# A change to a kernel

A Trainium2 kernel in raw Bass for eight cores. Each change is traced through the code before it is run; then its result is given, and at the end why.

## The inputs

From the reference program:

~~~python
D_MODEL = 1024
BATCH = 8
SEQ = 2048
DEPTH = 2
DEC_BATCH = 128
DEC_SEQ = 4
PAST_LEN = 16384
PAGE_SIZE = 128
N_MIXERS = 2
N_RET_LAYERS = (DEPTH + 1) // 2
N_SWA_LAYERS = DEPTH // 2
RET_HEADS = 4
RET_DK = 256
RET_DV = 512
RET_CHUNK = 128
SWA_Q_HEADS = 16
SWA_KV_HEADS = 4
SWA_GROUP = SWA_Q_HEADS // SWA_KV_HEADS
SWA_HEAD_DIM = 64
WINDOW = 128
SWA_BLOCK = 128
ROPE_THETA = 10000.0
D_FF = -(-8 * D_MODEL // (3 * 256)) * 256
EPS = 1e-6
kernel_name = "retnet_swa_sink_hybrid_step"
F32 = jnp.float32
def setup_inputs(seed: int = 0) -> dict:
    key = jax.random.key(seed)
    ks = jax.random.split(key, 16)
    nrm = lambda k, shape, scale: jax.random.normal(k, shape, F32) * scale
    ret_in_w = 2 * RET_HEADS * RET_DK + 2 * RET_HEADS * RET_DV
    swa_in_w = (SWA_Q_HEADS + 2 * SWA_KV_HEADS) * SWA_HEAD_DIM
    buf = min(WINDOW, PAST_LEN)
    return {
        "x_prompt": nrm(ks[0], (BATCH, SEQ, D_MODEL), 1.0),
        "x_sample": nrm(ks[1], (DEC_BATCH, DEC_SEQ, D_MODEL), 1.0),
        "state_ret": nrm(ks[2], (N_RET_LAYERS, DEC_BATCH, RET_HEADS, RET_DK, RET_DV), 0.3),
        "cache_swa_k": nrm(ks[3], (N_SWA_LAYERS, DEC_BATCH, buf, SWA_KV_HEADS, SWA_HEAD_DIM), 1.0),
        "cache_swa_v": nrm(ks[4], (N_SWA_LAYERS, DEC_BATCH, buf, SWA_KV_HEADS, SWA_HEAD_DIM), 1.0),
        "norm_mix": 1.0 + nrm(ks[5], (DEPTH, D_MODEL), 0.02),
        "norm_ffn": 1.0 + nrm(ks[6], (DEPTH, D_MODEL), 0.02),
        "w_ret_in": nrm(ks[7], (N_RET_LAYERS, D_MODEL, ret_in_w), D_MODEL ** -0.5),
        "w_ret_out": nrm(ks[8], (N_RET_LAYERS, RET_HEADS * RET_DV, D_MODEL), (RET_HEADS * RET_DV) ** -0.5),
        "w_swa_in": nrm(ks[9], (N_SWA_LAYERS, D_MODEL, swa_in_w), D_MODEL ** -0.5),
        "w_swa_out": nrm(ks[10], (N_SWA_LAYERS, SWA_Q_HEADS * SWA_HEAD_DIM, D_MODEL), (SWA_Q_HEADS * SWA_HEAD_DIM) ** -0.5),
        "swa_q_norm": 1.0 + nrm(ks[11], (N_SWA_LAYERS, SWA_HEAD_DIM), 0.02),
        "swa_k_norm": 1.0 + nrm(ks[12], (N_SWA_LAYERS, SWA_HEAD_DIM), 0.02),
        "swa_sinks": nrm(ks[13], (N_SWA_LAYERS, SWA_Q_HEADS), 1.0),
        "w_ffn_in": nrm(ks[14], (DEPTH, D_MODEL, 2 * D_FF), D_MODEL ** -0.5),
        "w_ffn_out": nrm(ks[15], (DEPTH, D_FF, D_MODEL), D_FF ** -0.5),
    }
~~~

## The kernel

This version passes the check below. Parts that the changes do not touch are left out, as marked.

~~~python
from contextlib import ExitStack
import itertools
import numpy as np
import concourse.bass as bass
import concourse.mybir as mybir
from concourse.bass_utils import run_bass_kernel_spmd
F32 = mybir.dt.float32
BF16 = mybir.dt.bfloat16
AF = mybir.ActivationFunctionType
ALU = mybir.AluOpType
AX = mybir.AxisListType
ENGS = ("pe", "act", "dve", "pool", "sp")
D = 1024
SEQ = 2048
NT = 16
NS = 64
NB = 16
TS = 4
PAST = 16384
RH, RDK, RDV = 4, 256, 512
QH, KVH, HD = 16, 4, 64
DFF = 2816
NU = DFF // 128
EPS = 1e-6
TOKS = SEQ + NS
LOOK = {"pe": 48, "act": 32, "dve": 32, "pool": 24, "sp": 24}
WINDOW = {"pe": 4000, "act": 4000, "dve": 4000, "pool": 4000, "sp": 1500}
LAT = {"pe": 0.28, "act": 0.12, "dve": 0.12, "pool": 0.15, "sp": 0.1}
SAME = {"pe": 0.0, "act": 0.06, "dve": 0.06, "pool": 0.1, "sp": 0.0}
TBL_PEN = 120
# ... lines 31 to 37 stand in the diff
    def __init__(self, eng, emit):
        self.eng = eng
        self.emit = emit
        self.deps = []
        self.idx = -1
        self.sig = False
        self.sigcnt = 0
        self.slot = None
# ... lines 46 to 70 left out
class PV:
# ... lines 72 to 79 left out
    def rearrange(self, pat, **kw):
        f = self.fn
        return PV(self.vb, lambda b: f(b).rearrange(pat, **kw))
    def unsqueeze(self, d):
        f = self.fn
        return PV(self.vb, lambda b: f(b).unsqueeze(d))
    def broadcast_to(self, shp):
        f = self.fn
        return PV(self.vb, lambda b: f(b).broadcast_to(shp))
# ... lines 89 to 92 left out
class Prog:
# ... lines 94 to 96 left out
        self.last_w = {}
        self.readers = {}
        self.slot_cnt = {}
        self.stack = ExitStack()
# ... lines 101 to 108 left out
    def sbuf(self, name, shape, dtype):
        return self.stack.enter_context(self.nc.sbuf_tensor(name, list(shape), dtype))
    def psum(self, name, shape, dtype):
        return self.stack.enter_context(self.nc.psum_tensor(name, list(shape), dtype))
# ... lines 113 to 115 left out
    def _first_touch(self, k, deps):
        n = self._name(k)
        ks = self.keys_of.setdefault(n, set())
# ... lines 119 to 132 left out
    def _track(self, op, reads, writes):
        deps = op.deps
# ... lines 135 to 153 left out
    def op(self, eng, emit, reads=(), writes=(), after=(), dur=0.3, tbl=None):
# ... lines 155 to 161 left out
        vs = {}
# ... lines 163 to 171 left out
    def dma(self, eng, out, in_, slot, reads=(), writes=(), new_gen=True, after=(), **kw):
        def emit(e, out=out, in_=in_, kw=kw):
            return e.dma_start(out=out, in_=in_, **kw)
        o = Op(eng, emit)
        o.is_dma = True
        self.nseq += 1
        o.seq = self.nseq
        o.prio = self.nseq + self.bias
        nb = 4
        for d_ in out.shape:
            nb *= d_
        o.nbytes = nb
        o.idx = len(self.ops[eng])
        self.ops[eng].append(o)
        o.deps.extend(after)
        c = self.slot_cnt.get(slot, 0)
        if new_gen:
            o.pre_slot_wait = c
        o.slot = slot
        o.cnt = c + 1
        self.slot_cnt[slot] = c + 1
        self._track(o, reads, writes)
        return o
# ... lines 195 to 221 left out
    def schedule(self):
# ... lines 223 to 228 left out
        for o in sorted(allops, key=lambda x: x.seq):
# ... lines 230 to 239 left out
            for d in ds.values():
                succ[id(d)].append((o, o.is_dma and d.is_dma and d in extra and d not in o.deps and o.pre_slot_wait == 0))
# ... lines 242 to 280 left out
        def decide(e):
# ... lines 282 to 294 left out
            for p, sq, i in few:
# ... lines 296 to 322 left out
                key = (q, k2, sq)
# ... lines 324 to 328 left out
        while done < total:
# ... lines 330 to 392 left out
            for s_, issue_only in succ[id(o)]:
                k = id(s_)
                tt = st + 0.1 if issue_only else (fin if s_.eng != e or o.is_dma else t_eng[e] + SAME[e])
# ... lines 396 to 407 left out
    def build(self, resched=True):
# ... lines 409 to 415 left out
        while moved:
            moved = False
            for e in ENGS:
                ops = self.ops[e]
                kn = known[e]
                while ptr[e] < len(ops):
# ... lines 422 to 445 left out
                    for k, v in sorted(need.items(), key=lambda kv: -(via[kv[0]].seq if kv[0] in via else 0)):
# ... lines 447 to 449 left out
                        o.waits.append((k, v))
                        if k[0] == "eng":
                            self.ops[k[1]][v].sig = True
                            src = self.ops[k[1]][v].know
                        else:
                            src = via[k].know if k in via else None
# ... lines 456 to 475 left out
        for e in ENGS:
            self.sems[e] = self.stack.enter_context(nc.semaphore("s_" + e))
        for s in self.slot_cnt:
            self.slot_sems[s] = self.stack.enter_context(nc.semaphore("d_" + str(s)))
# ... lines 480 to 516 left out
def build_consts():
# ... lines 518 to 531 left out
    qrow = np.zeros((RH, 128 + NS), np.float32)
    tt = np.tile(np.arange(TS, dtype=np.float32), NB)
# ... lines 534 to 537 left out
    kcol = np.zeros((128, 2 * RH), np.float32)
# ... lines 539 to 546 left out
    sdec = np.zeros((NS, RH, NS), np.float32)
# ... lines 548 to 571 left out
class Builder:
# ... lines 573 to 579 left out
        self.P = Prog(nc)
        self.din = {}
        self.dout = {}
        self.uid = 0
    def inp(self, name, shape):
        self.din[name] = self.nc.dram_tensor(name, list(shape), F32, kind="ExternalInput").ap()
        return self.din[name]
    def outp(self, name, shape):
        self.dout[name] = self.nc.dram_tensor(name, list(shape), F32, kind="ExternalOutput").ap()
        return self.dout[name]
    def init_mem(self, total_f32):
        self.R = self.P.sbuf("R", [128, total_f32], F32)
        self.R_total = total_f32 * 4
        self.live = {}
# ... lines 594 to 606 left out
        self.live[name] = (off, size)
# ... lines 608 to 641 left out
        for d_ in ap.shape[1:]:
            n *= d_
        return n
    def mm(self, out, lhsT, rhs, start, stop, reads, writes):
        return self.P.op("pe", lambda e: e.matmul(real(out), lhsT=lhsT, rhs=rhs, start=start, stop=stop), reads, writes,
                         dur=max(0.029, self._fsz(out) * 0.000422))
    def tr(self, out, in_, ident, reads, writes):
        return self.P.op("pe", lambda e: e.transpose(out=real(out), in_=in_, identity=ident), reads, writes, dur=0.06)
    _TBL = {"Silu": "silu", "Sqrt": "sqrt", "Exp": "exp", "Ln": "exp"}
    def act(self, out, in_, func, reads, writes, **kw):
        tbl = self._TBL.get(getattr(func, "name", str(func)).split(".")[-1])
        return self.P.op("act", lambda e: e.activation(out=real(out), in_=real(in_), func=func, **kw), reads, writes,
                         dur=(0.38 if "accum_out" in kw else 0.19) + self._fsz(out) * 0.000833, tbl=tbl)
    def _vd(self, out, eng):
        return 0.25 + self._fsz(out) * 0.0022 if eng == "pool" else 0.15 + self._fsz(out) * 0.00104
    def tt(self, out, in0, in1, op, reads, writes, eng="dve"):
        return self.P.op(eng, lambda e: e.tensor_tensor(out=out, in0=real(in0), in1=real(in1), op=op), reads, writes, dur=self._vd(out, eng))
    def ts(self, out, in0, s1, s2, op0, op1, reads, writes, eng="dve"):
# ... lines 660 to 664 left out
    def stt(self, out, in0, scalar, in1, op0, op1, reads, writes, eng="dve"):
        return self.P.op(eng, lambda e: e.scalar_tensor_tensor(out=out, in0=real(in0), scalar=scalar, in1=real(in1), op0=op0, op1=op1), reads, writes,
                         dur=self._vd(out, eng))
    def cp(self, out, in_, reads, writes, eng="dve"):
# ... lines 669 to 671 left out
    def memset(self, ap, val, writes, eng="dve"):
# ... lines 673 to 678 left out
    def bank(self, n=1, pin=False):
        vid = len(self.P.vb_of)
        vb = VBank(vid, n, pin)
        self.P.vb_of[vid] = vb
        return (vb, 0), [("ps", vid, j) for j in range(n)]
    def psf(self, i, n=1):
        vb, j = i
        PS = self.PS
        return PV(vb, lambda b: PS[:, b + j:b + j + n, :].rearrange("p a b -> p (a b)"))
    def psb(self, i):
        vb, j = i
        PS = self.PS
        return PV(vb, lambda b: PS[:, b + j, :].bitcast(BF16))
# ... lines 692 to 695 left out
class Mega(Builder):
    def plan_weights(self):
# ... lines 698 to 701 left out
        def rowpiece(name, w, r0, nchunk):
            pieces.append((name, [nchunk, D], w[r0:r0 + nchunk * 128, :].rearrange("(c p) n -> p c n", p=128)))
        wri, wro = d["w_ret_in"], d["w_ret_out"]
        only = self.only
        for h in range(RH if "ret" in only else 0):
            colpiece(f"rq{h}", wri, h * RDK, RDK)
            colpiece(f"rk{h}", wri, RH * RDK + h * RDK, RDK)
            colpiece(f"rv{h}", wri, 2 * RH * RDK + h * RDV, RDV)
            colpiece(f"rg{h}", wri, 2 * RH * RDK + RH * RDV + h * RDV, RDV)
            rowpiece(f"ro{h}", wro, h * RDV, RDV // 128)
        def ffn(l):
            wi, wo = d[f"w_ffn_in{l}"], d[f"w_ffn_out{l}"]
            u0 = 0
            for gi, G in enumerate(FFN_GROUPS):
                colpiece(f"fg{l}_{gi}", wi, u0 * 128, G * 128)
                colpiece(f"fu{l}_{gi}", wi, DFF + u0 * 128, G * 128)
                rowpiece(f"fo{l}_{gi}", wo, u0 * 128, G)
# ... lines 719 to 721 left out
        if "swa" in only:
            for j in range(3):
                colpiece(f"si{j}", d["w_swa_in"], j * 512, 512)
            rowpiece("so", d["w_swa_out"], 0, 8)
        if "ffn1" in only:
            ffn(1)
        self.W = {}
        self.wkey = {}
# ... lines 730 to 736 stand in the diff
                ptr = 0
            ev = [x for x in live if not (ptr + n <= x[0] or x[0] + x[1] <= ptr)]
            live = [x for x in live if x not in ev]
            live.append((ptr, n, name))
            v = self.WA[:, ptr:ptr + n].rearrange("p (a b) -> p a b", a=shp[0])
# ... lines 742 to 752 stand in the diff
            w = self.P.last_w.get(key)
            rs = self.P.readers.get(key, [])
            assert op.deps is not None
            op.deps.extend(rs)
            if w is not None:
                op.deps.append(w)
# ... lines 759 to 768 stand in the diff
        self.norm_ctx = {}
    def rsq(self, out, in_, n, keys):
        self.ts(in_, in_, EPS, None, ALU.add, None, keys, keys, eng="pool")
        self.tt(out, in_, self.mhalf[0:n, :].broadcast_to(list(in_.shape)), ALU.pow, keys + ["mhalf"], keys, eng="pool")
    def norm_tile(self, gi, t, part="ab"):
        n = 128 if t < NT else NS
        if "a" in part:
            i = self.norm_cnt % 2
            self.norm_cnt += 1
            self.norm_ctx[t] = i
            hb, hk = self.hbs[i], f"hb{i}"
            st = self.nst[:, i, :]
            sk = ("nst", i)
            xk = ("X", t)
            x = self.X[0:n, t, :]
            self.act(hb[0:n, :], x, AF.Square, [xk], [hk, sk], scale=D ** -0.5, accum_out=st[0:n, 0:1])
            self.rsq(st[0:n, 1:2], st[0:n, 0:1], n, [sk])
            self.act(hb[0:n, :], x, AF.Copy, [xk, sk], [hk], scale=st[0:n, 1:2])
        if "b" in part:
            i = self.norm_ctx.pop(t)
            hb, hk = self.hbs[i], f"hb{i}"
            bi, bk = self.bank()
            pb = self.psb(bi).rearrange("p (a b) -> p a b", a=8)
            for c in range(8):
                self.tr(pb[:, c, 0:n], hb[0:n, c * 128:(c + 1) * 128], self.ident[0:n, 0:n], [hk, "ident"], bk)
            self.tt(self.HT[:, :, t * 128:t * 128 + n], pb[:, :, 0:n], self.gainT[:, gi, :].unsqueeze(2).broadcast_to([128, 8, n]), ALU.mult,
                    bk + ["gainT"], [("HT", t)])
    def retention(self, next_norm):
        P = self.P
        lg = _ret_lg()
        g128 = [float(np.exp(np.float32(128.0) * lg[h])) for h in range(RH)]
        g4 = [float(np.exp(np.float32(4.0) * lg[h])) for h in range(RH)]
        A = self.alloc
        rcos, rsin = self.rcos, self.rsin
# ... lines 803 to 810 stand in the diff
        ta = A("ta", [512], F32); tb = A("tb", [512], F32)
        vc = [A(f"vc{i}", [512], BF16) for i in range(2)]; sg4 = A("sg4", [4, 512], BF16)
        sTm = [A(f"sTm{i}", [128], BF16) for i in range(2)]
        ktok = [A(f"ktok{i}", [256], BF16) for i in range(2)]
        gated = A("gated", [512], BF16); oTg = A("oTg", [4, 128], BF16)
        Sf = A("Sf", [2, 512], F32); Sb = A("Sb", [2, 512], BF16)
        rst = A("rst", [2, 4], F32)
        qr_s = A("qr_s", [2, NS], BF16); kr_s = A("kr_s", [2, NS], BF16); qd_s = A("qd_s", [2, NS], BF16)
        v_s = A("v_s", [512], BF16); sg_s = A("sg_s", [512], BF16); ktok_s = A("ktok_s", [256], BF16)
        sTm_s = A("sTm_s", [NS], BF16)
        qpad = [A(f"qpad{i}", [2, NS], BF16) for i in range(2)]
        kpad = [A(f"kpad{i}", [256], BF16) for i in range(2)]
        S0 = [A(f"S0_{i}", [2, 512], F32) for i in range(2)]
        S0b = A("S0b", [2, 512], BF16)
        for i in range(2):
            self.memset(qpad[i], 0.0, [f"qpad{i}"])
        HT, X, ident = self.HT, self.X, self.ident
        state, ss_out, sp_out = self.din["state"], self.dout["ss_out"], self.dout["sp_out"]
        gcnt = [0]
        pend_nb = []
        def rope(ps_i, keys, n, tok0, out, outkey, scale):
# ... lines 832 to 842 stand in the diff
            w = self.W[wname]
            for oc in range(2):
                for dc in range(8):
                    self.mm(self.psf((bi[0], bi[1] + oc))[:, 0:n], w[:, dc, oc * 128:(oc + 1) * 128], HT[:, dc, tok0:tok0 + n],
                            dc == 0, dc == 7, [self.wkey[wname]] + htkeys, [bk[oc]])
            return bi, bk
        def proj_tm(wname, n, tok0, htkeys):
            bi, bk = self.bank(1)
            w = self.W[wname]
            for dc in range(8):
                self.mm(self.psf(bi)[0:n, :], HT[:, dc, tok0:tok0 + n], w[:, dc, :], dc == 0, dc == 7,
                        [self.wkey[wname]] + htkeys, bk)
            return bi, bk
        def gn_elem(n, o_bank, o_keys, sgbuf, sgkey):
            i = gcnt[0] % 2
            gcnt[0] += 1
            r_ = rst[:, i, :]; rk = ("rst", i)
            self.act(gated[0:n, :], self.psf(o_bank)[0:n, :], AF.Square, o_keys, ["gated", rk], scale=RDV ** -0.5, accum_out=r_[0:n, 0:1])
            self.rsq(r_[0:n, 2:3], r_[0:n, 0:1], n, [rk])
            self.stt(gated[0:n, :], self.psf(o_bank)[0:n, :], r_[0:n, 2:3], sgbuf[0:n, :], ALU.mult, ALU.mult,
                     o_keys + [rk, sgkey], ["gated"])
        def gn_tr(n):
            ti, tk = self.bank()
            pb = self.psb(ti).rearrange("p (a b) -> p a b", a=8)
            for ec in range(4):
                self.tr(pb[:, ec, 0:n], gated[0:n, ec * 128:(ec + 1) * 128], ident[0:n, 0:n], ["gated", "ident"], tk)
            self.act(oTg[:, :, 0:n], pb[:, 0:4, 0:n], AF.Copy, tk, ["oTg"])
        def gn_out(h, n, xt):
            yi, yk = self.bank(2)
            wo = self.W[f"ro{h}"]
            for hf in range(2):
                for ec in range(4):
                    self.mm(self.psf((yi[0], yi[1] + hf))[0:n, :], oTg[:, ec, 0:n], wo[:, ec, hf * 512:(hf + 1) * 512], ec == 0, ec == 3,
                            ["oTg", self.wkey[f"ro{h}"]], [yk[hf]])
            xv = X[0:n, xt, :]
            self.tt(xv, xv, self.psf(yi, 2)[0:n, :], ALU.add, [("X", xt)] + yk, [("X", xt)])
            if h == RH - 1 and "nonext" not in self.dbg:
                if n == 128:
                    next_norm(xt, "a")
                    pend_nb.append(xt)
                else:
                    next_norm(xt)
        for h in range(RH):
            P.dma("sp", decT, c["c_decT"][:, h, :], slot="c2", writes=["decT"])
# ... lines 887 to 920 stand in the diff
            for s in range(4):
                tok0 = s * 512
                htk = [("HT", 4 * s + i) for i in range(4)]
                qb = qr[s % 2]; kb = kr[s % 2]; qbk = f"qr{s % 2}"; kbk = f"kr{s % 2}"
                bi, bk = proj_fm(f"rq{h}", 512, tok0, htk)
                rope(bi, bk, 512, tok0, qb, qbk, 1.0)
                bi, bk = proj_fm(f"rk{h}", 512, tok0, htk)
                rope(bi, bk, 512, tok0, kb, kbk, 1.0 / 16.0)
# ... lines 929 to 934 stand in the diff
                    t0 = cidx * 128
                    hk1 = [("HT", cidx)]
                    i2 = cidx % 2
                    qdb = qd[i2]; qdk = f"qd{i2}"
                    stb = sTm[i2]; stk = f"sTm{i2}"
                    ktb = ktok[i2]; ktk = f"ktok{i2}"
                    vcb = vc[i2]; vck = f"vc{i2}"
# ... lines 942 to 944 left out
                    s0k = f"S0_{r}"; qpk = f"qpad{r}"; kpk = f"kpad{r}"
                    ti, tk = self.bank()
                    pb = self.psb(ti).rearrange("p (a b) -> p a b", a=8)
                    for hf in range(2):
                        self.tr(pb[:, hf, :], kb[:, hf, c0:c0 + 128], ident, [kbk, "ident"], tk)
                    self.act(ktb, pb[:, 0:2, :].rearrange("p a b -> p (a b)"), AF.Copy, tk + ["kcol"], [ktk], scale=kcol[:, h:h + 1])
                    self.act(S0b.rearrange("p a b -> p (a b)"), S0[r].rearrange("p a b -> p (a b)"), AF.Copy, [s0k], ["S0b"])
                    self.cp(qpad[r][:, :, 4 * b:4 * b + 4], qd_s[:, :, 4 * b:4 * b + 4], ["qd_s"], [qpk])
                    self.ts(kpad[r][0:NS, :], ktok_s[0:NS, :], rowmask[0:NS, b:b + 1], None, ALU.mult, None, ["ktok_s", "rowmask"], [kpk])
                    bi, bk = proj_tm(f"rv{h}", 128, t0, hk1)
                    self.act(vcb, self.psf(bi), AF.Copy, bk, [vck])
                    ui, uk = self.bank(2)
                    for hf in range(2):
                        self.mm(self.psf((ui[0], ui[1] + hf)), ktb[:, hf * 128:(hf + 1) * 128], vcb, True, True, [ktk, vck], [uk[hf]])
                    Sfv = Sf.rearrange("p a b -> p (a b)")
                    self.stt(Sfv, Sfv, g128[h], self.psf(ui, 2), ALU.mult, ALU.add, ["Sf"] + uk, ["Sf"])
                    for hf in range(2):
                        self.mm(self.psf(osi)[0:NS, :], qpad[r][:, hf, :], S0b[:, hf, :], False, (b == NB - 1 and hf == 1),
# ... lines 963 to 974 left out
                    si, sk_ = self.bank()
# ... lines 976 to 1010 left out
    def ffn(self, l, last, next_norm=None):
        P = self.P
        A = self.alloc
# ... lines 1014 to 1018 left out
        HT, X = self.HT, self.X
        tiles = [(s * 512, 512, [("HT", 4 * s + i) for i in range(4)]) for s in range(4)] + [(SEQ, NS, [("HT", NT)])]
        ng = len(FFN_GROUPS)
        uidx = 0
        for gi, G in enumerate(FFN_GROUPS):
            wg, wu, wo = self.W[f"fg{l}_{gi}"], self.W[f"fu{l}_{gi}"], self.W[f"fo{l}_{gi}"]
            kg, ku, ko = self.wkey[f"fg{l}_{gi}"], self.wkey[f"fu{l}_{gi}"], self.wkey[f"fo{l}_{gi}"]
            for si, (tok0, n, htk) in enumerate(tiles):
                ab = aT[si % 2]; abk = f"aT{t}{si % 2}"
                for u in range(G):
                    sb = sgl[uidx % 2]; sbk = f"sgl{t}{uidx % 2}"
                    uidx += 1
                    g2_, gk2 = self.bank(2)
                    gi_, gk = g2_, gk2[0:1]
                    ui_, uk = (g2_[0], 1), gk2[1:2]
                    for dc in range(8):
                        self.mm(self.psf(gi_)[:, 0:n], wg[:, dc, u * 128:(u + 1) * 128], HT[:, dc, tok0:tok0 + n], dc == 0, dc == 7,
                                [kg] + htk, gk)
                    for dc in range(8):
                        self.mm(self.psf(ui_)[:, 0:n], wu[:, dc, u * 128:(u + 1) * 128], HT[:, dc, tok0:tok0 + n], dc == 0, dc == 7,
                                [ku] + htk, uk)
                    self.act(sb[:, 0:n], self.psf(gi_)[:, 0:n], AF.Silu, gk, [sbk])
                    self.tt(ab[:, u, 0:n], sb[:, 0:n], self.psf(ui_)[:, 0:n], ALU.mult, [sbk] + uk, [(abk, u)])
                pend_norm = []
                for tt_ in range((n + 127) // 128):
                    m = min(128, n - tt_ * 128)
                    xt = (tok0 // 128 + tt_) if tok0 < SEQ else NT
                    yi, yk = self.bank(2)
                    for hf in range(2):
                        for u in range(G):
# ... lines 1049 to 1055 stand in the diff
                        if xt < NT:
                            P.dma("sp", self.dout["yp"][xt * 128:(xt + 1) * 128, :], xv, slot="yo", reads=[("X", xt)], new_gen=False)
                        else:
# ... lines 1059 to 1064 stand in the diff
        c = self.din
        scos = A("scos", [NT + 1, 32], F32); ssin = A("ssin", [NT + 1, 32], F32)
        gq = A("gq", [2, 64], F32)
        esink = A("esink", [16], F32); esinkp = A("esinkp", [16], F32)
        ones = A("ones", [128], BF16)
        P.dma("sp", scos, c["c_scos"][:, :, :], slot="c0", writes=["scos"])
        P.dma("sp", ssin, c["c_ssin"][:, :, :], slot="c1", writes=["ssin"])
        P.dma("sp", gq[:, 0, :], c["swa_q_norm"][0:1, :].partition_broadcast(128), slot="c5", writes=[("gq", 0)])
        P.dma("sp", gq[:, 1, :], c["swa_k_norm"][0:1, :].partition_broadcast(128), slot="c8", writes=[("gq", 1)])
        P.dma("sp", esink, c["swa_sinks"][0:1, :].partition_broadcast(128), slot="c6", writes=["esink"])
        for hk_ in range(4):
            for hf in range(2):
                for g_ in range(2):
                    hd = 4 * hk_ + 2 * g_ + hf
                    col = hk_ * 4 + hf * 2 + g_
                    P.dma("sp", esinkp[:, col:col + 1], c["swa_sinks"][0:1, hd:hd + 1].partition_broadcast(128), slot="c7",
                          writes=[("esinkp", col)], new_gen=False)
        self.memset(ones, 1.0, ["ones"])
        self.swa_c = (scos, ssin, gq, esink, esinkp, ones)
    def swa(self, next_norm):
        P = self.P
        A = self.alloc
        c = self.din
        HT, X, ident = self.HT, self.X, self.ident
        scos, ssin, gq, esink, esinkp, ones = self.swa_c
        band, cmask, nmask = self.band, self.cmask, self.nmask
# ... lines 1091 to 1109 left out
        wso, kso = self.W["so"], self.wkey["so"]
# ... lines 1111 to 1160 left out
        def front_tr(n_, fr):
# ... lines 1162 to 1166 left out
            ti, tk = self.bank()
            pb = self.psb(ti).rearrange("p (a b) -> p a b", a=8)
# ... lines 1169 to 1171 left out
            ti, tk = self.bank()
            pb = self.psb(ti).rearrange("p (a b) -> p a b", a=8)
# ... lines 1174 to 1176 left out
        def scores(n_, hk_):
# ... lines 1178 to 1182 left out
            si, sk_ = self.bank(2)
# ... lines 1184 to 1189 left out
            src = self.psf(si, 2).rearrange("p (h x) -> p h x", h=2)[:, :, 0:w_].rearrange("p h (k x) -> p h k x", k=nkb)
# ... lines 1191 to 1221 left out
        def o_tr(n_):
            ti, tk = self.bank()
            pb = self.psb(ti).rearrange("p (a b) -> p a b", a=8)
            for cc in range(8):
                self.tr(pb[:, cc, :], o_n[:, 2 * cc:2 * cc + 2, :].rearrange("p a b -> p (a b)"), ident, [("o_n", cc // 4), "ident"], tk)
            self.act(oT, pb, AF.Copy, tk, ["oT"])
        def o_mm(n_):
            yi, yk = self.bank(2)
            for hf in range(2):
                for cc in range(8):
                    self.mm(self.psf((yi[0], hf)), oT[:, cc, :], wso[:, cc, hf * 512:(hf + 1) * 512], cc == 0, cc == 7, ["oT", kso], [yk[hf]])
            xv = X[:, n_, :]
            self.tt(xv, xv, self.psf(yi, 2), ALU.add, [("X", n_)] + yk, [("X", n_)])
            next_norm(n_, "a")
        for n_ in range(nblk):
            if n_ == 0:
                front_tr(0, front(128, 0, [("HT", 0)], 0, mk_vdst(0), False))
            fr = None
            for pr in range(2):
                scores(n_, 2 * pr)
                scores(n_, 2 * pr + 1)
                if pr == 0 and n_ + 1 < nblk:
                    fr = front(128, (n_ + 1) * 128, [("HT", n_ + 1)], n_ + 1, mk_vdst(n_ + 1), n_ + 1 == NT - 1)
                pvmm(n_, 2 * pr)
                pvmm(n_, 2 * pr + 1)
            if fr is not None:
                front_tr(n_ + 1, fr)
            o_tr(n_)
            o_mm(n_)
# ... lines 1251 to 1258 stand in the diff
        pn = A("pn", [16, NS], BF16)
        kc = [A(f"kc{i}", [256], F32) for i in range(2)]; vcc = [A(f"vcc{i}", [256], F32) for i in range(2)]
        kcd = A("kcd", [4, 2, 64], BF16); vcd = [A(f"vcd{i}", [4, 2, 64], BF16) for i in range(2)]
        kTc = A("kTc", [4, 128], BF16); pc = [A(f"pc{i}", [16, TS], BF16) for i in range(2)]
        def vdst_s(ps, bk):
            self.act(vfs[0:NS, :], ps[0:NS, 256:512], AF.Copy, bk, ["vfs"])
            self.act(vdn[0:NS], ps[0:NS, 256:512].rearrange("p (a b) -> p a b", a=4).unsqueeze(2).broadcast_to([NS, 4, 2, 64]), AF.Copy,
                     bk, ["vdn"])
        q_r, qrk, kdup, kdk = front(NS, SEQ, [("HT", NT)], NT, vdst_s, True)
        self.free("qa", "qb_", "sq", "tabs0", "tabs1", "sst")
        dsb = A("dsb", [16, NS], F32); o_sn = A("o_sn", [16, NS], BF16)
        for b in range(NB):
            P.dma("sp", ks_out[b, 124:128, :], kf[4 * b:4 * b + 4, :], slot="kso2", reads=["kf"], new_gen=False)
            P.dma("sp", vs_out[b, 124:128, :], vfs[4 * b:4 * b + 4, :], slot="vso2", reads=["vfs"], new_gen=False)
        ti, tk = self.bank()
        pb = self.psb(ti).rearrange("p (a b) -> p a b", a=8)
        for cc in range(8):
            self.tr(pb[:, cc, 0:NS], q_r[0:NS, 2 * cc:2 * cc + 2, :].rearrange("p a b -> p (a b)"), ident[0:NS, 0:NS], [qrk, "ident"], tk)
        self.act(qT_s, pb[:, :, 0:NS], AF.Copy, tk, ["qT_s"])
        ti, tk = self.bank()
        pb = self.psb(ti).rearrange("p (a b) -> p a b", a=8)
        for hk_ in range(4):
            self.tr(pb[:, hk_, 0:NS], kdup[0:NS, hk_, :, :].rearrange("p a b -> p (a b)"), ident[0:NS, 0:NS], [kdk, "ident"], tk)
        self.act(kTd_s, pb[:, 0:4, 0:NS], AF.Copy, tk, ["kTd_s"])
        si, sk_ = self.bank(2)
        for hf in range(2):
# ... lines 1285 to 1308 left out
        for b in range(NB):
# ... lines 1310 to 1317 left out
            ti, tk = self.bank()
            pb = self.psb(ti).rearrange("p (a b) -> p a b", a=8)
# ... lines 1320 to 1322 left out
            si, sk_ = self.bank(2)
# ... lines 1324 to 1328 left out
            pc4 = pcb.rearrange("p (k h g) t -> p k h (g t)", k=4, h=2)
            for hf in range(2):
                self.act(pc4[:, :, hf, :], self.psf((si[0], si[1] + hf))[:, 0:32].rearrange("p (k x) -> p k x", k=4), AF.Exp, [sk_[hf]], [pck],
                         scale=HD ** -0.5)
# ... lines 1333 to 1346 left out
        for hk_ in range(4):
            sl = slice(hk_ * 256, (hk_ + 1) * 256)
            self.tt(o_sn[:, 4 * hk_:4 * hk_ + 4, :].rearrange("p x (b t) -> p b x t", t=TS),
                    oacc[:, sl].rearrange("p (b x t) -> p b x t", x=4, t=TS), dsf[:, sl].rearrange("p (b x t) -> p b x t", x=4, t=TS),
                    ALU.mult, [ok_[hk_ // 2], "dsb"], ["o_sn"])
        xv = X[0:NS, NT, :]
        for hf2 in range(2):
            yi, yk = self.bank(2)
            for hf in range(2):
                idx = 0
                for hk_ in range(4):
                    for g_ in range(2):
                        cch = 2 * hk_ + g_
                        lh = o_sn[hf * 64:(hf + 1) * 64, hk_ * 4 + hf * 2 + g_, :]
                        self.mm(self.psf((yi[0], yi[1] + hf))[0:NS, :], lh, wso[hf * 64:(hf + 1) * 64, cch, hf2 * 512:(hf2 + 1) * 512],
                                idx == 0, idx == 7, ["o_sn", kso], [yk[hf]])
                        idx += 1
            xh = xv[:, hf2 * 512:(hf2 + 1) * 512]
            for hf in range(2):
                self.tt(xh, xh, self.psf((yi[0], yi[1] + hf))[0:NS, :], ALU.add, [("X", NT), yk[hf]], [("X", NT)])
        next_norm(NT)
        self.free("scos", "ssin", "gq", "esink", "esinkp", "ones",
                  "q_r0", "kdup0", "kdup1", "kf",
                  "vfs", "vdn", "qT_s", "kTd_s", "pn", "kc0", "kc1", "vcc0", "vcc1", "kcd", "vcd0", "vcd1", "kTc", "pc0", "pc1",
                  "dsb", "o_sn")
    def build(self, consts):
# ... lines 1373 to 1379 stand in the diff
        for k, v in consts.items():
            inp(k, v.shape)
        outp("yp", [SEQ, D]); outp("ys", [NS, D]); outp("sp_out", [RH, RDK, RDV]); outp("ss_out", [NB, RH, RDK, RDV])
        outp("kp", [128, 256]); outp("vp", [128, 256]); outp("ks", [NB, 128, 256]); outp("vs", [NB, 128, 256])
        st = self.stage
        if isinstance(st, (set, frozenset, tuple, list)):
            self.only = set(st)
# ... lines 1387 to 1390 left out
        self.X = self.alloc("Xbuf", [NT + 1, D], F32)
        self.HT = self.alloc("HTbuf", [8, TOKS], BF16)
        self.WA = self.alloc("WAbuf", [W_ELEMS], BF16)
        self.ident = self.alloc("ident", [128], BF16)
        self.mhalf = self.alloc("mhalf", [1], F32)
        self.memset(self.mhalf, -0.5, ["mhalf"])
        P.dma("pool", self.ident, self.din["c_ident"][:, :], slot="cid", writes=["ident"])
        self.band = self.alloc("band", [2, 128], BF16)
        self.cmask = self.alloc("cmask", [TS], BF16)
# ... lines 1400 to 1419 stand in the diff
            self.retention(nn(1))
        else:
            self.free("rcos", "rsin")
            for t in allt:
                self.norm_tile(1, t)
        if "dumpx" in self.dbg:
            for t in range(NT):
                P.dma("sp", self.dout["yp"][t * 128:(t + 1) * 128, :], self.X[:, t, :], slot="yo", reads=[("X", t)], new_gen=False)
# ... lines 1428 to 1431 left out
        else:
            for t in allt:
                self.norm_tile(2, t)
        if "swa" in only:
            self.swa(nn(3))
        else:
            for t in allt:
                self.norm_tile(3, t)
# ... lines 1440 to 1449 left out
        m = Mega(stage=stage)
        nc = m.build(consts)
        _CACHE[stage] = (nc, consts)
    return _CACHE[stage]
def kernel(x_prompt, x_sample, state_ret, cache_swa_k, cache_swa_v, norm_mix, norm_ffn,
           w_ret_in, w_ret_out, w_swa_in, w_swa_out, swa_q_norm, swa_k_norm, swa_sinks,
           w_ffn_in, w_ffn_out, _stage=99):
# ... lines 1457 to 1463 stand in the diff
    }
    shared.update(consts)
    in_maps = []
    for c in range(8):
        m = dict(shared)
        m["xp"] = f(x_prompt[c])
        m["xs"] = f(x_sample[NB * c:NB * (c + 1)]).reshape(NS, D)
        m["state"] = f(state_ret[0, NB * c:NB * (c + 1)])
        m["ck"] = f(cache_swa_k[0, NB * c:NB * (c + 1)]).reshape(NB, 128, 256)
        m["cv"] = f(cache_swa_v[0, NB * c:NB * (c + 1)]).reshape(NB, 128, 256)
        in_maps.append(m)
    res = run_bass_kernel_spmd(nc, in_maps, core_ids=list(range(8)))
    rs = res.results
    y_p = np.stack([r["yp"] for r in rs], 0).astype(np.float32)
    y_s = np.concatenate([r["ys"].reshape(NB, TS, D) for r in rs], 0).astype(np.float32)
    st_p = np.stack([r["sp_out"] for r in rs], 0)[None].astype(np.float32)
    st_s = np.concatenate([r["ss_out"] for r in rs], 0)[None].astype(np.float32)
    k_p = np.stack([r["kp"].reshape(128, KVH, HD) for r in rs], 0)[None].astype(np.float32)
    v_p = np.stack([r["vp"].reshape(128, KVH, HD) for r in rs], 0)[None].astype(np.float32)
    k_s = np.concatenate([r["ks"].reshape(NB, 128, KVH, HD) for r in rs], 0)[None].astype(np.float32)
    v_s = np.concatenate([r["vs"].reshape(NB, 128, KVH, HD) for r in rs], 0)[None].astype(np.float32)
    return (y_p, y_s, st_p, st_s, k_p, v_p, k_s, v_s)
~~~

## The check

Each version is built for the chip and then run in the instruction-level simulator with its race detector on. The run must end, and the outputs must be finite and agree with the reference within bounds. A version can fail by a data race, a semaphore race, a deadlock, NaN or inf, wrong values, a read of memory that it has not written, or a refusal by the build. The simulator fills memory that was never written with NaN and refuses most reads of bytes that still belong to an earlier tile.

## Change 1, to the kernel above

~~~diff
--- before.py
+++ after.py
@@ -31,7 +31,7 @@
 EPS_T = 0.05
 RESERVE = 2
 AHEAD = 12
-DMA_RATE = 190e3
+DMA_RATE = 230e3
 class Op:
     __slots__ = ("eng", "emit", "deps", "idx", "sig", "sigcnt", "slot", "cnt", "is_dma", "waits", "pre_slot_wait", "seq", "dur", "tbl", "reg", "vbs", "fin", "st",
                  "know", "prio", "nbytes")
@@ -730,7 +730,8 @@
         live = []
         ptr = 0
         self.evictions = []
-        prev_w = None
+        prev_w = []
+        self.wop = {}
         for i, (name, shp, src) in enumerate(pieces):
             n = int(np.prod(shp))
             if ptr + n > W_ELEMS:
@@ -742,11 +743,32 @@
             self.W[name] = v
             key = ("W", name)
             self.wkey[name] = key
-            op = self.P.dma("pool", v, src, slot=("w", i % 8), writes=[key], after=([prev_w] if prev_w is not None else []))
-            prev_w = op
+            op = self.P.dma("pool", v, src, slot=("w", i % 8), writes=[key], after=prev_w[-2:-1])
+            prev_w.append(op)
+            self.wop[name] = op
+            if i == 1:
+                self.load_rope(0)
+            elif i == 3:
+                self.load_rope(4, prev_w[2:3])
+            elif i == 4:
+                self.load_rope(1, prev_w[3:4])
+            elif i == 5:
+                self.load_rope(2, prev_w[4:5])
+                self.load_rope(3, prev_w[4:5])
+            elif i == 7:
+                self.load_late(prev_w[6:7])
             for x in ev:
                 self.evictions.append((op, x[2]))
             ptr += n
+    def load_rope(self, s, after=()):
+        a, n = s * 512, 512 if s < 4 else NS
+        for buf, nm in ((self.rcos, "rcos"), (self.rsin, "rsin")):
+            self.P.dma("pool", buf[:, a:a + n], self.din["c_" + nm][:, a:a + n], slot=("pc", nm, s), writes=[(nm, s)], after=after)
+    def load_late(self, after):
+        d = self.din
+        self.P.dma("pool", self.band, d["c_band"][:, :, :], slot="pc2", writes=["band"], after=after)
+        self.P.dma("pool", self.cmask, d["c_cmask"][:, :], slot="pc3", writes=["cmask"], after=after)
+        self.P.dma("pool", self.nmask[0:NS], d["c_nmask"][:, :], slot="pc4", writes=["nmask"], after=after)
     def resolve_evictions(self):
         for op, name in self.evictions:
             key = ("W", name)
@@ -759,10 +781,7 @@
     def norm_setup(self):
         P = self.P
         self.gainT = self.alloc("gainT", [4, 8], F32)
-        srcs = [("norm_mix", 0), ("norm_ffn", 0), ("norm_mix", 1), ("norm_ffn", 1)]
-        for i, (nm, l) in enumerate(srcs):
-            P.dma("sp", self.gainT[:, i, :], self.din[nm][l:l + 1, :].rearrange("o (c p) -> p (o c)", p=128), slot="gT",
-                  writes=["gainT"], new_gen=False, allow_slow_non_contiguous=True)
+        P.dma("sp", self.gainT, self.din["norms"][:, :, :], slot="gT", writes=["gainT"])
         self.hbs = [self.alloc(f"hb{i}", [D], BF16) for i in range(2)]
         self.nst = self.alloc("nst", [2, 4], F32)
         self.norm_cnt = 0
@@ -803,8 +822,6 @@
         decT = A("decT", [128], F32); qrow = A("qrow", [128 + NS], F32); kcol = A("kcol", [2 * RH], F32)
         sdec = A("sdec", [NS], F32); rowmask = A("rowmask", [NB], F32)
         c = self.din
-        P.dma("sp", kcol, c["c_kcol"][:, :], slot="c4", writes=["kcol"])
-        P.dma("sp", rowmask[0:NS], c["c_rowmask"][:, :], slot="c6", writes=["rowmask"])
         qr = [A(f"qr{i}", [2, 512], BF16) for i in range(2)]
         kr = [A(f"kr{i}", [2, 512], BF16) for i in range(2)]
         qd = [A(f"qd{i}", [2, 128], BF16) for i in range(2)]
@@ -832,11 +849,11 @@
             x1 = self.psf(ps_i)[:, 0:n]; x2 = self.psf((ps_i[0], ps_i[1] + 1))[:, 0:n]
             cs = rcos[:, tok0:tok0 + n]; sn = rsin[:, tok0:tok0 + n]
             a = ta[:, 0:n]; b_ = tb[:, 0:n]
-            self.stt(a, x1, scale, cs, ALU.mult, ALU.mult, [keys[0], "rcos"], ["ta"])
-            self.stt(b_, x2, scale, sn, ALU.mult, ALU.mult, [keys[1], "rsin"], ["tb"])
+            self.stt(a, x1, scale, cs, ALU.mult, ALU.mult, [keys[0], ("rcos", tok0 // 512)], ["ta"])
+            self.stt(b_, x2, scale, sn, ALU.mult, ALU.mult, [keys[1], ("rsin", tok0 // 512)], ["tb"])
             self.tt(out[:, 0, 0:n], a, b_, ALU.subtract, ["ta", "tb"], [outkey])
-            self.stt(a, x2, scale, cs, ALU.mult, ALU.mult, [keys[1], "rcos"], ["ta"])
-            self.stt(b_, x1, scale, sn, ALU.mult, ALU.mult, [keys[0], "rsin"], ["tb"])
+            self.stt(a, x2, scale, cs, ALU.mult, ALU.mult, [keys[1], ("rcos", tok0 // 512)], ["ta"])
+            self.stt(b_, x1, scale, sn, ALU.mult, ALU.mult, [keys[0], ("rsin", tok0 // 512)], ["tb"])
             self.tt(out[:, 1, 0:n], a, b_, ALU.add, ["ta", "tb"], [outkey])
         def proj_fm(wname, n, tok0, htkeys):
             bi, bk = self.bank(2)
@@ -887,34 +904,45 @@
             P.dma("sp", qrow, c["c_qrow"][:, h, :], slot="c3", writes=["qrow"])
             P.dma("sp", sdec[0:NS], c["c_sdec"][:, h, :], slot="c5", writes=["sdec"])
             if h == 0:
-                self.norm_tile(0, NT)
+                P.dma("sp", kcol, c["c_kcol"][:, :], slot="c4", writes=["kcol"])
+                P.dma("sp", rowmask[0:NS], c["c_rowmask"][:, :], slot="c6", writes=["rowmask"])
+                self.load_x(NT, after=[self.wop["rv0"]])
+                for t in range(4, 8):
+                    self.load_x(t, after=[self.wop["rv0"]])
                 for t in range(NT if "normup" in self.dbg else 4):
                     self.norm_tile(0, t)
-            st_keys = [("HT", NT)]
-            bi, bk = proj_fm(f"rq{h}", NS, SEQ, st_keys)
-            rope(bi, bk, NS, SEQ, qr_s, "qr_s", 1.0)
-            bi, bk = proj_fm(f"rk{h}", NS, SEQ, st_keys)
-            rope(bi, bk, NS, SEQ, kr_s, "kr_s", 1.0 / 16.0)
-            self.tt(qd_s, qr_s, qrow[:, 128:128 + NS].unsqueeze(1).broadcast_to([128, 2, NS]), ALU.mult, ["qr_s", "qrow"], ["qd_s"])
-            bi, bk = proj_tm(f"rv{h}", NS, SEQ, st_keys)
-            self.act(v_s[0:NS, :], self.psf(bi)[0:NS, :], AF.Copy, bk, ["v_s"])
-            bi, bk = proj_tm(f"rg{h}", NS, SEQ, st_keys)
-            self.act(sg_s[0:NS, :], self.psf(bi)[0:NS, :], AF.Silu, bk, ["sg_s"])
-            ti, tk = self.bank()
-            pb = self.psb(ti).rearrange("p (a b) -> p a b", a=8)
-            for hf in range(2):
-                self.tr(pb[0:NS, hf, :], kr_s[:, hf, :], ident, ["kr_s", "ident"], tk)
-            self.act(ktok_s[0:NS, :], pb[0:NS, 0:2, :].rearrange("p a b -> p (a b)"), AF.Copy, tk + ["kcol"], ["ktok_s"],
-                     scale=kcol[0:NS, RH + h:RH + h + 1])
-            si, sk_ = self.bank()
-            for hf in range(2):
-                self.mm(self.psf(si)[0:NS, 0:NS], kr_s[:, hf, :], qr_s[:, hf, :], hf == 0, hf == 1, ["kr_s", "qr_s"], sk_)
-            self.tt(sTm_s[0:NS, :], self.psf(si)[0:NS, 0:NS], sdec[0:NS, :], ALU.mult, sk_ + ["sdec"], ["sTm_s"])
-            osi, osk = self.bank(1, True)
-            self.mm(self.psf(osi)[0:NS, :], sTm_s[0:NS, :], v_s[0:NS, :], True, False, ["sTm_s", "v_s"], osk)
+                self.norm_tile(0, NT)
+            def sample_pre():
+                st_keys = [("HT", NT)]
+                bi, bk = proj_fm(f"rq{h}", NS, SEQ, st_keys)
+                rope(bi, bk, NS, SEQ, qr_s, "qr_s", 1.0)
+                bi, bk = proj_fm(f"rk{h}", NS, SEQ, st_keys)
+                rope(bi, bk, NS, SEQ, kr_s, "kr_s", 1.0 / 16.0)
+                self.tt(qd_s, qr_s, qrow[:, 128:128 + NS].unsqueeze(1).broadcast_to([128, 2, NS]), ALU.mult, ["qr_s", "qrow"], ["qd_s"])
+                bi, bk = proj_tm(f"rv{h}", NS, SEQ, st_keys)
+                self.act(v_s[0:NS, :], self.psf(bi)[0:NS, :], AF.Copy, bk, ["v_s"])
+                bi, bk = proj_tm(f"rg{h}", NS, SEQ, st_keys)
+                self.act(sg_s[0:NS, :], self.psf(bi)[0:NS, :], AF.Silu, bk, ["sg_s"])
+                ti, tk = self.bank()
+                pb = self.psb(ti).rearrange("p (a b) -> p a b", a=8)
+                for hf in range(2):
+                    self.tr(pb[0:NS, hf, :], kr_s[:, hf, :], ident, ["kr_s", "ident"], tk)
+                self.act(ktok_s[0:NS, :], pb[0:NS, 0:2, :].rearrange("p a b -> p (a b)"), AF.Copy, tk + ["kcol"], ["ktok_s"],
+                         scale=kcol[0:NS, RH + h:RH + h + 1])
+                si, sk_ = self.bank()
+                for hf in range(2):
+                    self.mm(self.psf(si)[0:NS, 0:NS], kr_s[:, hf, :], qr_s[:, hf, :], hf == 0, hf == 1, ["kr_s", "qr_s"], sk_)
+                self.tt(sTm_s[0:NS, :], self.psf(si)[0:NS, 0:NS], sdec[0:NS, :], ALU.mult, sk_ + ["sdec"], ["sTm_s"])
+                osi, osk = self.bank(1, True)
+                self.mm(self.psf(osi)[0:NS, :], sTm_s[0:NS, :], v_s[0:NS, :], True, False, ["sTm_s", "v_s"], osk)
+                return osi, osk
             for b in range(2):
                 P.dma("sp", S0[b % 2], state[b, h].rearrange("(c p) e -> p c e", p=128), slot=("s0", b % 2),
-                      writes=[f"S0_{b % 2}"])
+                      writes=[f"S0_{b % 2}"], after=[self.wop["rv0"]])
+            if h == 0:
+                for t in range(8, NT):
+                    self.load_x(t, after=[self.wop["rg0" if t < 12 else "ro0"]])
+                self.wop["rq1"].deps.append(self.P.last_w[("X", NT - 1)])
             self.memset(Sf, 0.0, ["Sf"])
             self.memset(Sb, 0.0, ["Sb"])
             prev = None
@@ -929,6 +957,8 @@
                 for cc in range(4):
                     bi, bk = proj_tm(f"rg{h}", 128, tok0 + cc * 128, [("HT", 4 * s + cc)])
                     self.act(sg4[:, cc, :], self.psf(bi), AF.Silu, bk, [("sg4", cc)])
+                if s == 0:
+                    osi, osk = sample_pre()
                 for cc in range(4):
                     cidx = s * 4 + cc
                     c0 = cc * 128
@@ -1049,7 +1079,7 @@
                             self.mm(self.psf((yi[0], yi[1] + hf))[0:m, :], ab[:, u, tt_ * 128:tt_ * 128 + m], wo[:, u, hf * 512:(hf + 1) * 512],
                                     u == 0, u == G - 1, [(abk, u), ko], [yk[hf]])
                     xv = X[0:m, xt, :]
-                    self.tt(xv, xv, self.psf(yi, 2)[0:m, :], ALU.add, [("X", xt)] + yk, [("X", xt)])
+                    self.mark = self.tt(xv, xv, self.psf(yi, 2)[0:m, :], ALU.add, [("X", xt)] + yk, [("X", xt)])
                     if next_norm is not None and gi == ng - 1:
                         pend_norm.append(xt)
                     if last and gi == ng - 1:
@@ -1059,6 +1089,9 @@
                             P.dma("sp", self.dout["ys"][:, :], xv, slot="yo", reads=[("X", xt)], new_gen=False)
                 for xt in pend_norm:
                     next_norm(xt)
+            if l == 0 and gi == 0:
+                P.dma("sp", self.dout["ks"][:, 0:124, :], self.din["ck"][:, 4:128, :], slot="kso", after=[self.mark])
+                P.dma("sp", self.dout["vs"][:, 0:124, :], self.din["cv"][:, 4:128, :], slot="vso", after=[self.mark])
     def swa_consts(self):
         P = self.P
         A = self.alloc
@@ -1251,8 +1284,6 @@
             next_norm(n_, "b")
         ck, cv = c["ck"], c["cv"]
         ks_out, vs_out = self.dout["ks"], self.dout["vs"]
-        P.dma("sp", ks_out[:, 0:124, :], ck[:, 4:128, :], slot="kso")
-        P.dma("sp", vs_out[:, 0:124, :], cv[:, 4:128, :], slot="vso")
         self.free("vf", "vaug0", "vaug1", "vaug2", "qT0", "qT1", "kTd0", "kTd1", "kTd2", "pT0", "pT1", "o_n", "oT", "dn")
         vfs = A("vfs", [256], F32); vdn = A("vdn", [4, 2, 64], BF16)
         qT_s = A("qT_s", [8, NS], BF16); kTd_s = A("kTd_s", [4, NS], BF16)
@@ -1373,7 +1404,7 @@
         P = self.P
         inp, outp = self.inp, self.outp
         inp("xp", [SEQ, D]); inp("xs", [NS, D]); inp("state", [NB, RH, RDK, RDV]); inp("ck", [NB, 128, 256]); inp("cv", [NB, 128, 256])
-        inp("norm_mix", [2, D]); inp("norm_ffn", [2, D])
+        inp("norms", [128, 4, 8])
         inp("w_ret_in", [D, 6144]); inp("w_ret_out", [2048, D]); inp("w_swa_in", [D, 1536]); inp("w_swa_out", [D, D])
         inp("swa_q_norm", [1, 64]); inp("swa_k_norm", [1, 64]); inp("swa_sinks", [1, 16])
         inp("w_ffn_in0", [D, 2 * DFF]); inp("w_ffn_in1", [D, 2 * DFF]); inp("w_ffn_out0", [DFF, D]); inp("w_ffn_out1", [DFF, D])
@@ -1400,20 +1431,18 @@
         self.nmask = self.alloc("nmask", [NS], BF16)
         self.rcos = self.alloc("rcos", [TOKS], BF16)
         self.rsin = self.alloc("rsin", [TOKS], BF16)
-        cdin = self.din
-        P.dma("pool", self.rcos, cdin["c_rcos"][:, :], slot="pc0", writes=["rcos"])
-        P.dma("pool", self.rsin, cdin["c_rsin"][:, :], slot="pc1", writes=["rsin"])
-        P.dma("pool", self.band, cdin["c_band"][:, :, :], slot="pc2", writes=["band"])
-        P.dma("pool", self.cmask, cdin["c_cmask"][:, :], slot="pc3", writes=["cmask"])
-        P.dma("pool", self.nmask[0:NS], cdin["c_nmask"][:, :], slot="pc4", writes=["nmask"])
-        P.dma("sp", self.X[0:NS, NT, :], self.din["xs"][:, :], slot=("x", NT), writes=[("X", NT)])
-        xl = []
-        for t in range(NT):
-            xl.append(P.dma("sp", self.X[:, t, :], self.din["xp"][t * 128:(t + 1) * 128, :], slot=("x", t), writes=[("X", t)],
-                            after=([xl[t - 4]] if t >= 4 else [])))
+        self.norm_setup()
+        xl = [None] * (NT + 1)
+        def load_x(t, after=()):
+            if t < NT:
+                xl[t] = P.dma("sp", self.X[:, t, :], self.din["xp"][t * 128:(t + 1) * 128, :], slot=("x", t), writes=[("X", t)], after=after)
+            else:
+                xl[t] = P.dma("sp", self.X[0:NS, NT, :], self.din["xs"][:, :], slot=("x", NT), writes=[("X", NT)], after=after)
+        self.load_x = load_x
+        for t in range(4):
+            load_x(t)
         self.plan_weights()
         only = self.only
-        self.norm_setup()
         nn = lambda gi, le=False: (lambda t, part="ab": self.norm_tile(gi, t, part))
         allt = list(range(NT)) + [NT]
         if "ret" in only:
@@ -1457,7 +1486,7 @@
     nc, consts = _get_program(_stage)
     f = lambda a: np.ascontiguousarray(np.asarray(a, dtype=np.float32))
     shared = {
-        "norm_mix": f(norm_mix), "norm_ffn": f(norm_ffn),
+        "norms": f(np.stack([norm_mix[0], norm_ffn[0], norm_mix[1], norm_ffn[1]], 0).reshape(4, 8, 128).transpose(2, 0, 1)),
         "w_ret_in": f(w_ret_in[0]), "w_ret_out": f(w_ret_out[0]), "w_swa_in": f(w_swa_in[0]), "w_swa_out": f(w_swa_out[0]),
         "swa_q_norm": f(swa_q_norm), "swa_k_norm": f(swa_k_norm), "swa_sinks": f(swa_sinks),
         "w_ffn_in0": f(w_ffn_in[0]), "w_ffn_in1": f(w_ffn_in[1]), "w_ffn_out0": f(w_ffn_out[0]), "w_ffn_out1": f(w_ffn_out[1]),
~~~

### Trace

**Step 1. Hunks in order.**
- `DMA_RATE`: 190e3 becomes 230e3.
- `plan_weights`: `prev_w` becomes a list, each weight DMA is `after=prev_w[-2:-1]`, and `wop` is kept. Rope and mask loads go between the pieces with slots `("pc", nm, s)`, pc2, pc3, pc4.
- `norm_setup`: one `gainT` load from the new input `norms`.
- `retention`: `kcol` and `rowmask` loads move into `h == 0`. `rope` reads keys `("rcos", s)` and `("rsin", s)`. X loads are spread out and gated on weights. The sample preamble becomes `sample_pre()`, called at `s == 0`. `S0` gains `after`, and `rq1` gains a dependency on X tile 15.
- `ffn`: `self.mark`, and the bulk `ks`/`vs` copies for rows 0 to 123, moved from `swa`.
- `build` and host: `norms` declared and fed, `norm_setup` earlier, `load_x` defined.

**Step 2. `gainT` layout.** The old load put `norm[c*128+p]` at `gainT[p, i, c]`. The host stacks mix0, ffn0, mix1, ffn1, reshapes to (4, 8, 128), and `transpose(2, 0, 1)` gives [128, 4, 8] with element [p, i, c] equal to `norm_i[c*128+p]`. The order matches the old `srcs`. Both sides are fp32 on SP, so no cast is asked of a hardware-generated DMA. `inp("norms", [128, 4, 8])` agrees. Values are unchanged.

**Step 3. Rope tables.** Do the five pieces cover 2112 columns? s = 0..3 give 512 each from 0, 512, 1024, 1536; s = 4 gives 64 from 2048. Calls: i=1 → 0, i=3 → 4, i=4 → 1, i=5 → 2 and 3. All five are loaded. Readers use `tok0 // 512`: 0, 1, 2, 3, and 2048 // 512 = 4 for the sample. Each key therefore has a writer that is recorded in `plan_weights`, before `retention` records a reader.

These DMAs cast fp32 to bf16 and are issued from `"pool"`; the Trainium skill's DMA page ties casting to that path. Freeing `"rcos"` must now find tuple keys. `_first_touch` groups keys by `self._name(k)`, and `gq` with keys `("gq", 0)` is already freed by plain name. The body of `_name` is left out; the grouping is what the printed line shows.

**Step 4. Gates of the inserted loads.** Pieces are 0 rq0, 1 rk0, 2 rv0, 3 rg0, 4 ro0, 5 rq1, 6 rk1, 7 rv1. At i=3 the append has happened, so `prev_w[2:3]` is rv0; `[3:4]` at i=4 is rg0; `[4:5]` at i=5 is ro0; `[6:7]` at i=7 is rk1. No slice is empty. Band and masks get their loads at i=7, under the keys they had before.

**Step 5. Weight slot semaphores.** i=0 and i=1 have no predecessor, i=2 waits for 0, i=3 for 1, a middle i=20 waits for 18. Could two DMAs of one slot be in flight? Slot `i % 8` repeats after eight, and the step-two chain orders i after i-8; `o.pre_slot_wait = c` asks for it too. The count cannot be met by mixed increments.

**Step 6. Evictions without a full chain.** This needs care. `live = [x for x in live if x not in ev]` drops a piece as soon as a new one touches part of it. If op i overlaps half of x and op i+1 the other half, only op i gets x's readers as dependencies. Formerly i+1 followed i. Now it follows only i-1.

Two cases. If the pool queue keeps i before i+1, the wait for x's readers is passed on the issuing sequencer before i+1 goes out; the DMA page says semaphore waits happen there, before dispatch. Then x's readers are done. If `schedule` puts i+1 first, that cover is gone.

Sizes: rq and rk are 2048 elements; rv, rg and ro are 4096; an FFN piece is 1024·G. A 2048 pair over one 4096 piece is the shape at issue, for example a later rq and rk over an earlier rg. Then rk still waits for the piece two before it, which may have evicted the neighbour of that rg. In `retention` the rg projections of a 512-token slice are recorded before its rv projections, so such a neighbour's last reader tends to be later. `W_ELEMS`, `FFN_GROUPS` and the scheduler's choice are left out, so neither the geometry nor a swap can be shown. This stays open as a possible race.

**Step 7. Late dependency of `rq1`.** `self.wop["rq1"].deps.append(self.P.last_w[("X", NT - 1)])` points to an op recorded later. Is there a cycle? X15 is after ro0; ro0 is after rv0; rv0 after rq0. None needs rq1. Rope 2 and 3 wait only on ro0. On SP, the loads ahead of X15 are X0..3, `gainT`, constants, X16, X4..7 (rv0), `S0` twice (rv0), X8..11 (rg0), X12..14 (ro0); none needs rq1. Dependencies on later-recorded ops are already created by `resolve_evictions` through `op.deps.extend(rs)`. No cycle arises.

**Step 8. X tiles.** Tiles 0..3 load in `build`, 16 and 4..7 at the top of h=0, 8..11 after rg0, 12..15 after ro0. All 17 are written. `norm_tile(0, t)` for 0..3 follows the first four, and `norm_tile(0, NT)` follows `load_x(NT, ...)`. Norms of later tiles fall in left-out lines inside the s loop, which stands after the block that loads 8..15. `xl` is filled through the closure without a name error.

**Step 9. `sample_pre`.** It returns `osi, osk` at s=0, ahead of the cc loop that uses `self.psf(osi)`, `qd_s` and `ktok_s`. For h=0 `HT` tile 16 is already normalised, and `("rcos", 4)` loaded. The accumulating bank is still requested with pin True, its first matmul has start True, and the `qpad` matmuls follow with start False. The call repeats for each h, reading the current h. Opening the bank later shortens its life, so bank pressure does not grow.

**Step 10. Moved constants.** `kcol` and `rowmask` load before `sample_pre` or the cc loop reads them, at h=0 only, and their buffers persist. Slot c6 keeps a generation wait for its second use.

**Step 11. `ks`/`vs` copies.** The new `if` sits in the gi loop after the si loop, so it runs once, for l=0, gi=0. `self.mark` is then the sample tile's add. `mark` relies on `P.op` returning its Op; that return is among the left-out lines. Rows 0..123 are disjoint from rows 124..127 written later, and the inputs are never written. No wait goes missing with the removed block.

**Step 12. Space and semaphores.** `norm_setup` moves ahead of `plan_weights`, which allocates nothing; SBUF is unchanged. Slots pc0 and pc1 go and ten come, eight more.

**Step 13. Weighing.** No certain fault was found. The riskiest new access is the weight DMA that fills the rest of a partly evicted piece; what covers it is the predecessor's wait on the same pool queue, if the order is kept. Should it fail, a data race would be met first. The forecast is a pass, with that reservation.

Verdict before the run: it passes the check (chance of passing: 73 in 100).

### Result

The version failed with a data race.

~~~text
RaceCondition: Single-core race (core 0)
WRITE(R) without proper synchronization with prior op READ(R) which is PE instruction #5535, but this WRITE is only synchronized with PE instructions through #5492. The current op is SDMA packets on SWDGE queue 0 (qPoolDynamic) engines 0,1,2,3,4,5,6,7,8,9,10,11,12,13,14,15 (#53 on engine 0).
Prior Instruction I-6377 :  PE Matmult out=[dt.float32@PS_set+2560:[[4096, 128], [1, 512]]] in=[dt.bfloat16@R_set+39040:[[106300, 128], [1, 512]], dt.bfloat16@R_set+72192:[[106300, 128], [1, 128]]] start_tensor_calc=False stop_tensor_calc=False tile_size=(128, 128) tile_position=(0, 0) 
Current Instruction I-18632 :  PL DMACopy out=[dt.bfloat16@R_set+72192:[[106300, 128], [512, 8], [1, 512]]] in=[dt.float32@w_swa_in_set+1024:[[1536, 128], [196608, 8], [1, 512]]] queue=qPoolDynamic mode=Copy oob_is_err=True cce_op=AluOpType.bypass single_packet=False ant_dge_precooked=False  update:S[d_('w', 0)]+=16
~~~

## Trying a fix

Step 6 found it. `R_set+72192` is WA element 20480, where `si2` starts. PE #5535 reads there with dc 2, so its piece starts under `si1`, which dropped it from `live`. `si2` lacked those readers, hence only #5492. Each overlapping DMA needs them, so `live` must keep remainders.

~~~diff
--- before.py
+++ after.py
@@ -739,4 +739,6 @@
             ev = [x for x in live if not (ptr + n <= x[0] or x[0] + x[1] <= ptr)]
             live = [x for x in live if x not in ev]
+            for a, m, nm in ev:
+                live += [(p, q - p, nm) for p, q in ((a, min(a + m, ptr)), (max(a, ptr + n), a + m)) if p < q]
             live.append((ptr, n, name))
             v = self.WA[:, ptr:ptr + n].rearrange("p (a b) -> p a b", a=shp[0])
~~~

Every weight DMA now inherits the readers and the writer of each piece whose bytes it covers, whatever order the pool queue takes, so the step-two chain no longer matters for this. The added edges are ones the old full chain implied, so a cycle is unlikely, and no space or semaphore is added. The remaining risk is a different schedule or a second race hidden behind this one. Chance of passing: 84 in 100.

The patched version passed the check.

The run confirms that `si2` was missing readers of an overlapped piece, and that keeping remainders in `live` supplies them. The race is cured; only the freedom to overwrite such a remainder early is given up. The piece's position under `si1` rests on the buffers' layout, set in the left-out `alloc`, and on the left-out `FFN_GROUPS`, though the cause says so flatly. That `si2` went out ahead of `si1` on the pool queue is inferred, because the body of `schedule` is mostly left out: in the other order the waits of `si1` for those readers would have come first. No printed line shows the same slip elsewhere. The patched version was not run on a chip.

## Why change 1 failed

Rule (code): a weight DMA may overwrite WA only after the last reader of the old bytes, and its dependencies, direct or through an earlier DMA, must say so when the scheduler may reorder. The first kernel dropped pieces from `live` too, but `after=([prev_w] ...)` passed the readers along. On a chip the matmul could load overwritten weights: the Trainium skill's architecture page calls unsynchronised access to the same memory a real hazard. That is not run.

The trace in hindsight. Step 6 found the mechanism and named both orders, but step 13 rested the pass on "if the order is kept". No printed line gives such an edge. `LOOK` gives pool 24, and `schedule` tries several candidates (`for p, sq, i in few`, with a key), which points to reordering rather than recorded order. With `prev_w[-2:-1]` the chain puts no edge between adjacent weight DMAs, so a swap had to be reckoned with.

Step 6's remark that a neighbour's last reader "tends to be later" gives no edge: a wait covers only the reads that PE makes up to the instruction waited for, and here the waits reached no further than #5492. Its example also stayed inside the retention pieces; `si1` and `si2`, two adjacent 4096-element pieces, were not tried. The exact overlap could not be computed without `W_ELEMS` and `FFN_GROUPS`, but the missing edge was printed. The patched version needs neither number: it keeps each uncovered part listed. The slot and gate counts in steps 3 to 5 and 12 recount correctly.

To carry over. When a serial chain between buffer-filling DMAs is loosened, check whether the eviction list hands a piece's readers to every DMA that overlaps it, not only the first. Do not count recorded queue order as an edge when the program has its own scheduler.
